# A change to a kernel

A Trainium2 kernel in Tile for eight cores. Each change is traced through the code before it is run; then its result is given, and at the end why.

## The inputs

From the reference program:

~~~python
D_MODEL = 2048
BATCH = 1
SEQ = 256
DEPTH = 1
CHUNK = 64
NORM_EPS = 1e-6
GDN_HEADS = 8
GDN_HEAD_DIM = 128
GDN_WIDTH = GDN_HEADS * GDN_HEAD_DIM
GDN_CONV = 4
ATT_HEADS = 8
ATT_HEAD_DIM = 128
ATT_WIDTH = ATT_HEADS * ATT_HEAD_DIM
ATT_LEFT_CHUNKS = 8
BAND = (ATT_LEFT_CHUNKS + 1) * CHUNK
REL_MAX = 256
REL_SIZE = REL_MAX + CHUNK
D_FF = 5504
IN_SPLIT = (GDN_WIDTH, GDN_WIDTH, GDN_WIDTH, GDN_WIDTH, GDN_HEADS, GDN_HEADS,
            ATT_WIDTH, ATT_WIDTH, ATT_WIDTH, D_MODEL, D_MODEL)
IN_WIDTH = sum(IN_SPLIT)
kernel_name = "hybrid_gdn_chunkattn_macaron_block"
_drawn_inputs = setup_float32
def setup_float32(seed: int = 0) -> dict:
    key = jax.random.key(0)
    ks = jax.random.split(key, 24)
    f32 = jnp.float32
    L = DEPTH
    nrm = lambda k, shape, fan_in: jax.random.normal(k, shape, f32) * (fan_in ** -0.5)
    gain = lambda k, shape: 1.0 + 0.02 * jax.random.normal(k, shape, f32)
    dt = jnp.exp(jax.random.uniform(ks[8], (L, GDN_HEADS), f32, math.log(1e-3), math.log(1e-1)))
    return {
        "x": jax.random.normal(ks[0], (BATCH, SEQ, D_MODEL), f32),
        "ffn1_norm": gain(ks[1], (L, D_MODEL)),
        "ffn1_w_gate": nrm(ks[2], (L, D_MODEL, D_FF), D_MODEL),
        "ffn1_w_up": nrm(ks[3], (L, D_MODEL, D_FF), D_MODEL),
        "ffn1_w_down": nrm(ks[4], (L, D_FF, D_MODEL), D_FF),
        "mix_norm": gain(ks[5], (L, D_MODEL)),
        "w_in": nrm(ks[6], (L, D_MODEL, IN_WIDTH), D_MODEL),
        "gdn_conv": nrm(ks[7], (L, GDN_CONV, 3 * GDN_WIDTH), GDN_CONV),
        "gdn_A_log": jnp.log(jax.random.uniform(ks[9], (L, GDN_HEADS), f32, 1.0, 16.0)),
        "gdn_dt_bias": dt + jnp.log(-jnp.expm1(-dt)),
        "gdn_out_norm": gain(ks[10], (L, GDN_HEAD_DIM)),
        "att_q_norm": gain(ks[11], (L, ATT_HEAD_DIM)),
        "att_k_norm": gain(ks[12], (L, ATT_HEAD_DIM)),
        "att_rel_bias": 0.1 * jax.random.normal(ks[13], (L, ATT_HEADS, REL_SIZE), f32),
        "w_branch_gdn": nrm(ks[14], (L, GDN_WIDTH, D_MODEL), GDN_WIDTH),
        "w_branch_att": nrm(ks[15], (L, ATT_WIDTH, D_MODEL), ATT_WIDTH),
        "w_out": nrm(ks[16], (L, D_MODEL, D_MODEL), D_MODEL),
        "ffn2_norm": gain(ks[17], (L, D_MODEL)),
        "ffn2_w_gate": nrm(ks[18], (L, D_MODEL, D_FF), D_MODEL),
        "ffn2_w_up": nrm(ks[19], (L, D_MODEL, D_FF), D_MODEL),
        "ffn2_w_down": nrm(ks[20], (L, D_FF, D_MODEL), D_FF),
    }
def setup_float32(seed=0):
    import zlib
    import numpy as np
    out = dict(_drawn_inputs(seed))
    spreads = {}
    factors = {'ffn1_norm': 5.903,
     'mix_norm': 5.132,
     'gdn_out_norm': 8.0,
     'att_q_norm': 8.0,
     'att_k_norm': 8.0,
     'att_rel_bias': 29.238,
     'ffn2_norm': 22.304}
    for name, (base, spread) in spreads.items():
        noise = np.random.default_rng([zlib.crc32(name.encode()), seed]).standard_normal(out[name].shape)
        drawn = base * np.exp(spread * noise) if base else spread * noise
        out[name] = __import__('jax').numpy.asarray(drawn.astype(out[name].dtype))
    for name, factor in factors.items():
        out[name] = (out[name] * factor).astype(out[name].dtype)
    return out
def setup_inputs():
    return {k: jnp.asarray(v).astype(jnp.bfloat16) for k, v in setup_float32(0).items()}
~~~

## The kernel

This version passes the check below. Parts that the changes do not touch are left out, as marked.

~~~python
import ml_dtypes
import numpy as np
import concourse.bass as bass
from concourse import mybir
F32 = mybir.dt.float32
BF = mybir.dt.bfloat16
H16 = mybir.dt.float16
ACT = mybir.ActivationFunctionType
OP = mybir.AluOpType
AX = mybir.AxisListType
ALL = ("core_a", "core_b", "hbm")
T = 256
EPS = 1e-6
NF = 5
TAIL = 48
def input_shard_spec():
    col = (None, None, ALL)
    return {
        "ffn1_w_gate": col, "ffn1_w_up": col, "ffn1_w_down": col,
        "ffn2_w_gate": col, "ffn2_w_up": col, "ffn2_w_down": col,
        "w_branch_gdn": col, "w_branch_att": col, "w_out": col,
        "mix_norm": (None, ALL), "ffn2_norm": (None, ALL),
        "gdn_A_log": (None, ALL), "gdn_dt_bias": (None, ALL),
        "att_rel_bias": (None, ALL, None),
    }
def _tables():
    sel = np.zeros((8, 128, 2), np.float32)
    for p in range(8):
        for r in range(8):
            sel[p, r * 16 + p, 0] = 1
            sel[p, r * 16 + 8 + p, 1] = 1
    return sel
def kernel(tc, ins, outs):
    nc = tc.nc
    PE, DVE, SC, GP, SP = nc.tensor, nc.vector, nc.scalar, nc.gpsimd, nc.sync
    G = [list(range(8))]
    out = outs[0]
    tsel = _tables()
    sel_d = nc.inline_tensor(tsel.reshape(8 * 128, 2).astype(ml_dtypes.bfloat16), name="sel_tab")
    pid = SP.partition_id()
    import contextlib
    with contextlib.ExitStack() as es:
        sb = es.enter_context(tc.sbuf_pool(name="sb", bufs=1))
        ps = es.enter_context(tc.psum_pool(name="ps", bufs=1))
        def S(shape, dt, name, tag=None, bufs=None):
            kw = {}
            if tag:
                kw["tag"] = tag
            if bufs:
                kw["bufs"] = bufs
            return sb.tile(shape, dt, name=name, **kw)
        cnt = [0]
        def acc():
            cnt[0] += 1
            return ps.tile([128, 2, T], F32, name=f"acc{cnt[0]}", tag="acc", bufs=4)
        def misc(shape=(128, 512), dt=F32):
            cnt[0] += 1
            return ps.tile(list(shape), dt, name=f"misc{cnt[0]}", tag="misc", bufs=3)
        def att(shape=(128, 512), dt=F32):
            cnt[0] += 1
            return ps.tile(list(shape), dt, name=f"att{cnt[0]}", tag="att", bufs=1)
        C = {"order": True}
        def pe(i):
            if C["order"]:
                dep(i, C.get("pe"), False)
                C["pe"] = i
            return i
        def mm(o, l, r, start, stop):
            return pe(PE.matmul(o, l, r, start=start, stop=stop))
        def mma(o, l, r, start, stop):
            return pe(PE.matmul(o, l, r, start=start, stop=stop, skip_group_check=True))
        def tr(o, i, ident):
            return pe(PE.transpose(o, i, ident))
        def dep(ins, on, sync=True):
            if on is not None:
                tc.add_manual_dep(ins.ins, on.ins.name, mybir.DependencyInfo(
                    mybir.DependencyClass.Sync if sync else mybir.DependencyClass.NoSync,
                    mybir.DependencyReason.DATA), reason="order")
        flight = []
        def load(dst, src, kb, on=None, window=2048, **kw):
            i = SP.dma_start(out=dst, in_=src, **kw)
            dep(i, on)
            tot = kb
            for j_, k_ in reversed(flight):
                if tot + k_ > window:
                    dep(i, j_)
                    break
                tot += k_
            flight.append((i, kb))
            return i
# ... lines 91 to 94 left out
        def load_x(q):
            SP.dma_start(out=xtt[:, :, q * 512:(q + 1) * 512],
                         in_=ins["x"][0, :, q * 512:(q + 1) * 512].rearrange("(t p) c -> p t c", p=128))
        load_x(0)
        SP.dma_start(out=n1r[:], in_=ins["ffn1_norm"][0, :].rearrange("(k p) -> k p", p=128))
        MC = [(0, 384), (384, 304)]
        def load_gu(pre, i, nm, on=None, split=4, window=2048):
            o, n = MC[i]
            w = S([128, 16, n], BF, f"{pre}{nm}{i}", tag=f"w{nm}{i}")
            k = 16 // split
            parts = []
            for q in range(split):
                parts.append(lambda on=on, q=q: load(w[:, q * k:(q + 1) * k, :], ins[f"{pre}_w_{nm}"][0, q * k * 128:(q + 1) * k * 128, o:o + n]
                                              .rearrange("(k p) c -> p k c", p=128), 4 * n // split, on, window))
            return w, parts
        def issue(parts):
            for f in parts:
                f()
        def load_d(pre, p, on=None, window=2048):
            v = ins[f"{pre}_w_down"][0].rearrange("(r f) c -> f r c", r=8)
            if p < NF:
                w = S([128, 8, 256], BF, f"{pre}dn{p}", tag=f"wdn{p}")
                load(w[:], v[p * 128:p * 128 + 128], 512, on, window)
                return w
            w = S([128, 3, 256], BF, f"{pre}dn{p}", tag=f"wdn{p}")
            vt = ins[f"{pre}_w_down"][0].rearrange("(r f) c -> r f c", r=8)
            for b in range(3):
                load(w[:, b, :], vt[:, 640 + b * 16:656 + b * 16, :], 64, on, window)
            return w
        K = {}
        def consts():
            SP.dma_start(out=nrow[0:2, :], in_=ins["mix_norm"][0, :].rearrange("(k p) -> k p", p=128))
            SP.dma_start(out=nrow[2:4, :], in_=ins["ffn2_norm"][0, :].rearrange("(k p) -> k p", p=128))
            for i, n in enumerate(("att_q_norm", "att_k_norm", "gdn_out_norm")):
                SP.dma_start(out=nrow[4 + i:5 + i, :], in_=ins[n][0:1, :])
            cwr = S([12, 128], BF, "cwr")
            for i in range(3):
                SP.dma_start(out=cwr[i * 4:i * 4 + 4, :], in_=ins["gdn_conv"][0, :, bass.ds(pid * 128 + i * 1024, 128)])
            wab = S([128, 2, 16], BF, "wab")
            SP.dma_start(out=wab[:], in_=ins["w_in"][0][bass.ds(pid * 256, 256), 4096:4112].rearrange("(k p) c -> p k c", p=128))
            K.update(cwr=cwr, wab=wab)
        def consts_late():
            alog = S([128, 1], BF, "alog")
            SP.dma_start(out=alog[:], in_=bass.AP(ins["gdn_A_log"], 0, [[0, 128], [1, 1]]), allow_slow_non_contiguous=True)
            dtb = S([128, 1], BF, "dtb")
            SP.dma_start(out=dtb[:], in_=bass.AP(ins["gdn_dt_bias"], 0, [[0, 128], [1, 1]]), allow_slow_non_contiguous=True)
            rel = ins["att_rel_bias"]
            Ha = S([128, 128], BF, "Ha")
            Hb = S([128, 128], BF, "Hb")
            GP.memset(Ha[:], -1e30)
            sel = S([128, 2], BF, "sel")
            K.update(sel=sel, alog=alog, dtb=dtb, Ha=Ha, Hb=Hb)
        def load_sel(on):
            dep(SP.dma_start(out=K["sel"][:], in_=sel_d[bass.ds(pid * 128, 128), :]), on)
        def consts_last(on):
            rel, Ha, Hb = ins["att_rel_bias"], K["Ha"], K["Hb"]
            dep(SP.dma_start(out=Hb[:], in_=bass.AP(rel, 64, [[1, 128], [1, 128]])), on)
            SP.dma_start(out=Ha[0:64, 64:128], in_=bass.AP(rel, 0, [[1, 64], [1, 64]]))
            SP.dma_start(out=Ha[64:128, :], in_=bass.AP(rel, 0, [[1, 64], [1, 128]]))
        wg1, wu1 = [], []
        for i in range(2):
            g_, gp_ = load_gu("ffn1", i, "gate", None, 4, 6144)
            u_, up_ = load_gu("ffn1", i, "up", None, 4, 6144)
            wg1.append(g_)
            wu1.append(u_)
            for q, (x_, y_) in enumerate(zip(gp_, up_)):
                issue([x_, y_])
                if i == 0 and q < 3:
                    load_x(q + 1)
        wd1 = [load_d("ffn1", p, None, 6144) for p in range(2)]
        consts()
        wd1 += [load_d("ffn1", 2, None, 6144), None, None, None]
        win = ins["w_in"][0]
        segs = {"gq": 0, "gk": 1024, "gv": 2048, "gz": 3072, "aq": 4112, "ak": 5136, "av": 6160}
        wi = {}
        def load_seg(n, on=None, half=None):
            if n not in wi:
                if n == "av":
                    pr = S([128, 2, 16, 128], BF, "wi_vz", tag="wi_vz")
                    wi["av"], wi["gz"] = pr[:, 0], pr[:, 1]
                else:
                    wi[n] = S([128, 16, 128], BF, "wi_" + n, tag="wi_" + n)
            ks = slice(0, 16) if half is None else slice(half * 4, half * 4 + 4)
            load(wi[n][:, ks, :], win[ks.start * 128:ks.stop * 128, bass.ds(pid * 128 + segs[n], 128)]
                 .rearrange("(k p) c -> p k c", p=128), 1024 if half is None else 256, on)
        def load_segj(n, j, r0, r1, on=None):
            if n not in wi:
                wi[n] = S([128, 16, 128], BF, "wi_" + n, tag="wi_" + n)
            load(wi[n][:].rearrange("p (r j) c -> p r j c", j=2)[:, r0:r1, j, :],
                 win[r0 * 256:r1 * 256, bass.ds(pid * 128 + segs[n], 128)]
                 .rearrange("(r j p) c -> p r j c", j=2, p=128)[:, :, j, :], (r1 - r0) * 64, on)
        def load_gate(n, o, parts=1):
            w = S([128, 16, 256], BF, "wi_" + n)
            m = 16 // parts
            for q in range(parts):
                load(w[:, q * m:(q + 1) * m, :], win[q * m * 128:(q + 1) * m * 128, bass.ds(pid * 256 + o, 256)]
                     .rearrange("(k p) c -> p k c", p=128), 1024 // parts)
            wi[n] = w
        wbr = {}
        def load_br(n, on=None):
            if not wbr:
                C["wbr"] = S([128, 2, 8, 256], BF, "wbr", tag="wup1")
            w = C["wbr"][:, len(wbr)]
            load(w, ins["w_branch_" + n][0].rearrange("(h p) c -> p h c", p=128), 512, on)
            wbr[n] = w
        idb = S([128, 128], BF, "idb")
        GP.memset(idb[:], 1.0)
        GP.affine_select(out=idb[:], in_=idb[:], pattern=[[-1, 128]], compare_op=OP.is_equal, fill=0.0, base=0,
                         channel_multiplier=1)
        idf_t = S([128, 128], F32, "idf")
        GP.tensor_copy(out=idf_t[:], in_=idb[:])
        idf = idf_t[:]
        epsc = S([128, 1], F32, "epsc")
        GP.memset(epsc[:], EPS)
        idh_t = S([128, 128], H16, "idh")
        GP.tensor_copy(out=idh_t[:], in_=idb[:])
        idh = idh_t[:]
        onesb = S([128, 128], BF, "onesb")
# ... lines 213 to 215 left out
        lnq = S([128, 1], F32, "lnq")
        GP.memset(lnq[:], float(-0.5 * np.log(128.0)))
        def split(hi, lo, src):
            DVE.tensor_copy(out=hi, in_=src)
            return DVE.tensor_tensor(out=lo, in0=src, in1=hi, op=OP.subtract)
        LN = lambda o, i, scale=1.0: sact(out=o, in_=i, func=ACT.Ln, bias=epsc[:], scale=scale)
        def rs(o, i, scale, tmp):
            LN(tmp, i, scale)
            return sact(out=o, in_=tmp, func=ACT.Exp, scale=-0.5)
        def sigmoid(v, src):
            sact(out=v, in_=src, func=ACT.Exp, scale=-1.0)
            sact(out=v, in_=v, func=ACT.Ln, bias=onesf[:, 0:1])
            sact(out=v, in_=v, func=ACT.Exp, scale=-1.0)
        tab = {"pre": None}
        def table(name, after=None):
            i = SC.preload_act_table_set(name)
            dep(i, after, False)
            tab["pre"] = i
        def sact(**kw):
            i = SC.activation(**kw)
            dep(i, tab["pre"], False)
            return i
        tn = ["L128", "L64", "U64", "L32", "U32", "Ld", "Ud", "caus", "J"]
        masks = S([128, len(tn), 128], BF, "masks")
        M = {n: masks[:, i, :] for i, n in enumerate(tn)}
        def make_masks():
            def asel(v, pattern, op, base, cm):
                GP.affine_select(out=v, in_=v, pattern=pattern, compare_op=op, fill=0.0, base=base, channel_multiplier=cm)
# ... lines 244 to 271 left out
        DVE.tensor_copy(out=n1f[:], in_=pn[:])
# ... lines 273 to 275 left out
        def x_part(kg):
            for c in range(2):
# ... lines 278 to 283 left out
                if c:
                    for k in range(2):
                        i = sact(out=hT[:, kt + k, :], in_=p[:, k, :], func=ACT.Copy, scale=n1f[:, kt + k:kt + k + 1])
                        dep(i, C.get("eva"), False)
                        C["eva"] = i
                else:
                    i = DVE.tensor_tensor(out=hT[:, kt:kt + 2, :], in0=p[:], op=OP.mult,
                                          in1=n1f[:, kt:kt + 2].unsqueeze(2).to_broadcast([128, 2, T]))
                    dep(i, C.get("evd"), False)
                    C["evd"] = i
        rbc1 = S([128, T], F32, "rbc1", tag="rbc13")
# ... lines 295 to 299 left out
        def x_sq(q):
            for t in range(2):
                i = sact(out=junk[:], in_=xtt[:, t, q * 512:(q + 1) * 512], func=ACT.Square, accum_out=ssq4[:, t, q:q + 1])
                dep(i, C.get("eva"), False)
                C["eva"] = i
        def x_stats():
            ssq0 = S([128, 2], F32, "ssq0")
            DVE.tensor_reduce(out=ssq0[:], in_=ssq4[:], axis=AX.X, op=OP.add)
            tm0 = S([128, 2], F32, "tm0")
            last_exp = rs(rs0[:], ssq0[:], 1.0 / 2048, tm0[:])
            split(rsh[:, 0], rsh[:, 1], rs0[:])
            GP.tensor_copy(out=xo[:], in_=xtt[:, :, bass.ds(GP.partition_id() * 256, 256)])
            table("silu_and_others", last_exp)
        def x_bcast():
            p = misc()
            for t in range(2):
                for s in range(2):
                    mma(p[:, t * 128:(t + 1) * 128], rsh[:, s, t:t + 1].to_broadcast([128, 128]), idb[:],
                        t == 0 and s == 0, s == 1)
            DVE.tensor_copy(out=rbc1[:], in_=p[:, 0:256])
        def ffn_up(pre, wg, wu, rhs_of, halves, rbc, cc, recvs, acts, after=None, mid=None):
            banks, started = {}, set()
            for gi_, ms in enumerate(((0, 1, 2), (3, 4, 5))):
# ... lines 323 to 325 left out
                def part(m, h, kts, xs=(0, 1)):
                    cs = slice(0, T) if h is None else slice(h * 128, (h + 1) * 128)
                    for kt in kts:
                        st = m not in started
                        started.add(m)
                        r = rhs_of(kt, h)
                        c = m % 3 * 128
                        if m < 5:
                            for x in xs:
                                C["part"] = mma(banks[m][:, x, cs], (wg, wu)[x][m // 3][:, kt, c:c + 128], r, st and x == 0,
                                                kt == 15)
                        else:
                            mma(banks[m][0:112, 0, cs], wt[:, kt, :], r, st, kt == 15)
                if gi_ == 1:
                    for q in range(4):
                        qs = slice(q * 4, q * 4 + 4)
                        for o_, w_ in ((0, wg), (64, wu)):
                            dep(DVE.tensor_copy(out=wt[:, qs, o_:o_ + 48], in_=w_[1][:, qs, 256:304]), C["evd"], False)
                if pre == "f1" and gi_ == 0:
                    for q in range(4):
                        for x in range(2):
                            for m in ms:
                                part(m, None, range(q * 4, q * 4 + 4), (x,))
                            if x == 0:
                                if q < 3:
                                    x_part(q + 1)
                                    if q > 0:
                                        x_sq(q - 1)
                                else:
                                    x_sq(2)
                                    x_sq(3)
# ... lines 357 to 366 left out
                elif gi_ == 1:
                    for m in ms:
                        part(m, None, range(16))
                else:
                    for h in (0, 1):
                        for ks in ((0, 2), (1, 3), (4, 6, 5, 7)) if h == 0 else (range(8),):
                            for m in ms:
                                part(m, h, ks)
# ... lines 375 to 381 left out
                    for m in ms:
                        part(m, 1, range(8, 16))
                if callable(cc):
                    cc, recvs, acts = cc()
                for m in ms:
                    n = 128 if m < 5 else TAIL
                    g = S([n, T], F32, pre + f"g{m}", tag="ffg", bufs=2)
                    u = S([n, T], F32, pre + f"u{m}", tag="ffu", bufs=2)
                    a = S([n, T], BF, pre + f"a{m}", tag=f"ffa{m}")
                    gp = banks[m][0:n, 0, :]
                    up, rb = (banks[m][:, 1, :], rbc) if m < 5 else (banks[m][64:112, 0, :], rbc[64:112])
                    DVE.tensor_tensor(out=g[:], in0=gp, in1=rbc[0:n], op=OP.mult)
                    C["silu"] = sact(out=g[:], in_=g[:], func=ACT.Silu)
                    DVE.tensor_tensor(out=u[:], in0=up, in1=rb, op=OP.mult)
                    C["evd"] = fin_ = DVE.tensor_tensor(out=a[:], in0=g[:], in1=u[:], op=OP.mult)
                    inc = cc.remote_dma_broadcast_einops(acts[m][:], a[:], remote_sem=recvs[m],
                                                         repeat="R p f -> S p R f" if m < 5 else
                                                         "R (b a) f -> S (R a) b f", sizes={"a": 16} if m == 5 else None)
                    cc.wait_inc(recvs[m], inc, acquire=[acts[m][:]])
                    if after:
                        after(m, fin_)
        def act_tiles(pre):
            return [S([128, 8 if m < 5 else 3, T], BF, f"{pre}act{m}", tag=f"act{m}") for m in range(6)]
        acts1 = act_tiles("f1")
        st1 = S([16, T], BF, "st1", tag="stx")
        abg = S([128, 2, T], BF, "abg", tag="abg")
        x1t = S([128, 2, 8, T], BF, "x1t")
        x1all = [x1t[:, j] for j in range(2)]
        @contextlib.contextmanager
        def coll(shared, n):
            with tc.collective(replica_groups=G, shared_outs=[s_[:] for s_ in shared], sems=n) as cc:
                C["cc"], C["s"] = cc, list(cc.sems)
                yield cc
        cs = es.enter_context(contextlib.ExitStack())
        def open_coll(shared, n):
            cs.close()
            return cs.enter_context(coll(shared, n))
        def send(dst, src, pat="R p f -> S p R f"):
            s = C["s"].pop()
            d = dst if isinstance(dst, bass.AP) else dst[:]
            inc = C["cc"].remote_dma_broadcast_einops(d, src if isinstance(src, bass.AP) else src[:], remote_sem=s, repeat=pat)
            C["cc"].wait_inc(s, inc, acquire=[d])
        wg2, wu2, wd2 = [None] * 2, [None] * 2, [None] * 6
        if True:
            cc = open_coll(acts1 + [x1t, st1, abg], 10)
            recvs = [C["s"].pop() for _ in range(6)]
            def after1(m, on):
                if m >= 3:
                    wd1[m] = load_d("ffn1", m, on, 2048)
                if m == 5:
                    load_segj("gk", 0, 0, 8)
                    load_segj("gq", 0, 0, 8)
            x_part(0)
            ffn_up("f1", wg1, wu1, lambda kt, h: hT[:, kt, :], [None], rbc1, cc, recvs, acts1, after1)
            consts_late()
            sel, alog, dtb, cwr, Ha, Hb, wab = [K[n] for n in ("sel", "alog", "dtb", "cwr", "Ha", "Hb", "wab")]
            table("natural_log_exp_and_others", C["silu"])
            pn = misc((128, 7), BF)
            tr(pn[:], nrow[:], idb[0:7, 0:7])
            nf = S([128, 7], F32, "nf")
            DVE.tensor_copy(out=nf[:], in_=pn[:])
            nmixf, nf2f = nf[:, 0:2], nf[:, 2:4]
            xoT = S([128, 2, T], F32, "xoT")
            p = misc((128, 2, T), BF)
            for j in range(2):
                for t in range(2):
                    tr(p[:, j, t * 128:(t + 1) * 128], xo[:, t, j * 128:(j + 1) * 128], idb[:])
            DVE.tensor_copy(out=xoT[:], in_=p[:])
            cwf = S([128, 3, 4], F32, "cwf")
            pcw = misc((128, 12), BF)
            tr(pcw[:], cwr[:], idb[0:12, 0:12])
            DVE.tensor_copy(out=cwf[:].rearrange("p s k -> p (s k)"), in_=pcw[:])
            yb = [acc(), acc()]
            for p, j in ((0, 0), (0, 1), (1, 0), (1, 1), (2, 0), (2, 1), (3, 0), (4, 0), (5, 0), (3, 1), (4, 1), (5, 1)):
                for r in range(8 if p < 5 else 3):
                    mma(yb[j][:, 0, :], wd1[p][:, r, j * 128:(j + 1) * 128], acts1[p][:, r, :],
                        p == 0 and r == 0, p == 5 and r == 2)
            dgt = S([128, 2048], BF, "dgt", tag="wdn0")
            dg = dgt[:].rearrange("p (a b) -> p a b", b=128)
            for s in range(3):
                for k in range(4):
                    DVE.tensor_scalar(out=dg[:, s * 4 + k, :], in0=idb[:], scalar1=cwf[:, s, k:k + 1], scalar2=None, op0=OP.mult)
            def keep_warm(n):
                p = att()
                for _ in range(n):
                    mm(p[:, 0:256], onesb[:], masks[:, 0:2, :], start=True, stop=True)
            def residual_send(pre, yb, coef, base, normf, xall, st, with_ab=None, after=None):
                xT = base
                wc = S([128, 2], F32, pre + "wc")
                DVE.tensor_scalar(out=wc[:], in0=normf, scalar1=coef, scalar2=None, op0=OP.mult)
                xw = [S([128, T], F32, pre + f"xw{j}", tag="ffg", bufs=2) for j in range(2)]
                for j in range(2):
                    DVE.tensor_scalar(out=xw[j][:], in0=base[:, j, :], scalar1=normf[:, j:j + 1], scalar2=None,
                                      op0=OP.mult)
                pay = [S([128, T], BF, pre + f"pay{j}", tag=f"pay{j}") for j in range(2)]
                sq = S([128, 2, T], BF, pre + "sq", tag="sq")
                sp_ps = misc()
                if with_ab is not None:
                    ab_ps = misc()
                for j in range(2):
                    pi = DVE.scalar_tensor_tensor(out=pay[j][:], in0=yb[j][:, 0, :], scalar=wc[:, j:j + 1],
                                                  in1=xw[j][:], op0=OP.mult, op1=OP.add)
                    send(xall[j], pay[j])
                    if j == 0:
                        load_segj("gk", 1, 0, 4, pi)
                    if j == 1:
                        load_segj("gk", 1, 4, 8, pi)
                        load_sel(pi)
                    DVE.scalar_tensor_tensor(out=xT[:, j, :], in0=yb[j][:, 0, :], scalar=coef, in1=base[:, j, :],
                                             op0=OP.mult, op1=OP.add)
                    sact(out=sq[:, j, :], in_=xT[:, j, :], func=ACT.Square)
                    if j == 1:
                        keep_warm(3)
                    mma(sp_ps[:, 0:256], onesb[:], sq[:, j, :], j == 0, j == 1)
                    if with_ab is not None:
                        mma(ab_ps[0:16, 0:256], with_ab[:, j, :], pay[j][:], j == 0, j == 1)
                ss = S([1, 2, T], BF, pre + "ss", tag="ss")
                split(ss[:, 0], ss[:, 1], sp_ps[0:1, 0:256])
                send(st, ss, "R p h f -> S (R h p) f")
                if with_ab is not None:
                    abp = S([16, 2, T], BF, pre + "abp")
                    pi = split(abp[:, 0], abp[:, 1], ab_ps[0:16, 0:256])
                    send(abg, abp, "R p h f -> S (R p) h f")
                between()
                if after:
                    after(1, pi)
                return xT
            def stats(st, rbc, on):
                p = misc()
                dep(mm(p[:, 0:256], onesb[0:16, :], st, start=True, stop=True), on, False)
                C["exp"] = rs(rbc, p[:, 0:256], 1.0 / 2048, rbc)
            def stats_col(pre, st):
                p = misc()
                for t in range(2):
                    mm(p[:, t:t + 1], st[:, t * 128:(t + 1) * 128], onesb[0:16, 0:1], start=True, stop=True)
                tm = S([128, 2], F32, pre + "tm")
                rc = S([128, 2], F32, pre + "rc")
                rs(rc[:], p[:, 0:2], 1.0 / 2048, tm[:])
                return rc
            def after_x1(j, on):
                load_segj("gq", 1, 0, 4, on)
                load_segj("gq", 1, 4, 8, on)
                consts_last(on)
                load_gate("ga", 9232, 4)
                load_seg("aq")
            bA, bB = acc(), acc()
            def between():
                for r in range(8):
                    mma(bA[:, 0, :], wi["gk"][:, 2 * r, :], x1all[0][:, r, :], r == 0, False)
                for r in range(8):
                    mma(bB[:, 0, :], wi["gq"][:, 2 * r, :], x1all[0][:, r, :], r == 0, False)
            x1T = residual_send("x1", yb, 0.5, xoT, nmixf, x1all, st1, wab, after_x1)
            for n in ("ak", "av", "gv", "gz"):
                load_seg(n)
            load_gate("gg", 7184)
            wo = S([128, 16, 256], BF, "wo")
            load_br("att")
            load_br("gdn")
            def load_wo(k0, k1, on=None):
                load(wo[:, k0:k1, :], ins["w_out"][0][k0 * 128:k1 * 128].rearrange("(k p) c -> p k c", p=128), (k1 - k0) * 64, on)
            load_wo(0, 12)
            g0, g0p = load_gu("ffn2", 0, "gate", None, 8, 2048)
            u0, u0p = load_gu("ffn2", 0, "up", None, 8, 2048)
            wg2[0], wu2[0] = g0, u0
            opened = set()
            H = [slice(0, 128), slice(128, 256)]
            def first(bank):
                st = bank.name not in opened
                opened.add(bank.name)
                return st
            def proj(bank, h, w, j, rs_=range(8)):
                for r in rs_:
                    mma(bank[:, h, :], w[:, 2 * r + j, :], x1all[j][:, r, :], first(bank), j == 1 and r == 7)
            def projv(bank, h, w, j, t):
                for r in range(8):
                    mma(bank[:, h, H[t]], x1all[j][:, r, H[t]], w[:, 2 * r + j, :], first(bank), j == 1 and r == 7)
            units, done = [], set()
            def unit(name, size, fn):
                units.append((name, size, fn))
            def fill(n):
                while n > 0 and units:
                    name, size, fn = units.pop(0)
                    fn()
                    done.add(name)
                    n -= size
            def need(name):
                while name not in done:
                    assert units, name
                    fill(1)
            B = {}
            def bank(n):
                if n not in B:
                    B[n] = acc()
                return B[n]
            def proj_units(n, bn, h):
                for j in range(2):
                    for x in range(2):
                        unit(f"{n}{j}{x}", 4, lambda j=j, x=x: proj(bank(bn), h, wi[n], j, range(4 * x, 4 * x + 4)))
            AR = {}
            dsz = {F32: 4, BF: 2, H16: 2}
            def arena(name, tag, nbytes):
                AR[name] = [S([128, nbytes // 2], BF, "ar_" + name, tag=tag), 0, nbytes]
            def V(name, dt, *shape):
                if name not in AR:
                    arena(name, "wi_" + name, 4096)
                t_, o, cap = AR[name]
                n = int(np.prod(shape))
                nb = n * dsz[dt]
                assert o + nb <= cap, (name, o, nb, cap)
                AR[name][1] = o + nb
                v = t_[:, o // 2:(o + nb) // 2]
                if dt is not BF:
                    v = v.bitcast(dt)
                if len(shape) == 2:
                    v = v.rearrange("p (a b) -> p a b", b=shape[1])
                elif len(shape) == 3:
                    v = v.rearrange("p (a b c) -> p a b c", b=shape[1], c=shape[2])
                return v
            T_ = {}
            def att_norm():
                aqk = V("gq", F32, 2, 256)
                DVE.tensor_tensor(out=aqk, in0=B["C"][:], in1=rbc2[:].unsqueeze(1).to_broadcast([128, 2, T]), op=OP.mult)
                arn = V("gq", BF, 1024)
                asq = arn[:, 0:512]
                sact(out=asq, in_=aqk.rearrange("p s t -> p (s t)"), func=ACT.Square)
                T_.update(aqk=aqk, asq=asq, arn=arn.bitcast(F32).rearrange("p (s t) -> p s t", s=2))
            def att_norm2():
# ... lines 609 to 615 left out
                DVE.tensor_copy(out=wqf[:, 1:2], in_=nf[:, 5:6])
                aqh = V("gk", H16, 2, 256)
                for s in range(2):
                    DVE.scalar_tensor_tensor(out=aqh[:, s, :], in0=T_["aqk"][:, s, :], scalar=wqf[:, s:s + 1],
                                             in1=arn[:, s, :], op0=OP.mult, op1=OP.mult)
                T_["aqh"] = aqh
            def att_v():
                vtok = S([128, 2, 128], H16, "vtok", tag="ffa3")
                for t in range(2):
                    DVE.tensor_scalar(out=vtok[:, t, :], in0=B["A"][:, 1, H[t]], scalar1=rc2[:, t:t + 1],
                                      scalar2=None, op0=OP.mult)
                T_["vtok"] = vtok
            def att_scores():
# ... lines 629 to 637 left out
                for qt in range(2):
                    nm = S([128, 1], F32, f"nm{qt}")
                    DVE.tensor_reduce(out=nm[:], in_=sc[qt], axis=AX.X, op=OP.max, negate=True)
                    l = S([128, 1], F32, f"l{qt}")
                    pr = V("gk", F32, (qt + 1) * 128)
                    sact(out=pr, in_=sc[qt], func=ACT.Exp, bias=nm[:], accum_out=l[:])
                    DVE.reciprocal(out=l[:], in_=l[:])
# ... lines 645 to 647 left out
            def att_tr():
                pt = att((128, 3, 128), H16)
                for i, (qt, kb) in enumerate(((0, 0), (1, 0), (1, 1))):
                    tr(pt[:, i, :], T_["prb"][qt][:, H[kb]], idh)
                PT = S([128, 3, 128], H16, "PT")
                DVE.tensor_copy(out=PT[:], in_=pt[:])
                T_["PT"] = PT
            def att_out():
                vtok, PT = T_["vtok"], T_["PT"]
                p = att()
                mma(p[:, 0:128], vtok[:, 0, :], PT[:, 0, :], True, True)
                mma(p[:, 128:256], vtok[:, 0, :], PT[:, 1, :], False, False)
                mma(p[:, 128:256], vtok[:, 1, :], PT[:, 2, :], False, True)
                oatt = S([128, T], BF, "oatt", tag="ffa0")
                i = DVE.tensor_copy(out=oatt[:], in_=p[:, 0:256])
                send(oatt_all, oatt)
                load_wo(12, 16, i)
            def z_gate():
                zf = V("gv", F32, 256)
                i = DVE.tensor_tensor(out=zf, in0=B["D"][:, 0, :], in1=rbc2[:], op=OP.mult)
                ze = V("gv", F32, 256)
                sigmoid(ze, zf)
                DVE.scalar_tensor_tensor(out=zf, in0=zf, scalar=nf[:, 6:7], in1=ze, op0=OP.mult, op1=OP.mult)
                T_["zf"] = zf
            def gate_mm(h, n, c, j):
                b = bank("G" + n)[:].rearrange("p a (b t) -> p (a b) t", t=128)
                s = 2 * h + c
                for r in range(8):
                    mma(b[:, s, :], wi[n][:, 2 * r + j, c * 128:c * 128 + 128], x1all[j][:, r, H[h]], first(bank("G" + n)),
                        j == 1 and r == 7)
            gates = {}
            def gate_fin(n, h):
                s_ = V("aq", F32, 2, 128)
                DVE.tensor_tensor(out=s_, in0=B["G" + n][:, :, H[h]] if n == "ga" else
                                  B["G" + n][:, h, :].rearrange("p (b t) -> p b t", t=128),
                                  in1=rbc2[:, H[h]].unsqueeze(1).to_broadcast([128, 2, 128]), op=OP.mult)
                sigmoid(s_, s_)
                gates[n, h] = s_
            def ga_part(c, q):
                b = bank("Gga")
                for r in (2 * q, 2 * q + 1):
                    for j in range(2):
                        mma(b[:, c, :], wi["ga"][:, 2 * r + j, c * 128:c * 128 + 128], x1all[j][:, r, :], first(b),
                            j == 1 and r == 7)
            proj_units("gq", "B", 0)
# ... lines 693 to 698 left out
            for j in range(2):
                for t in range(2):
                    unit(f"av{j}{t}", 4, lambda j=j, t=t: projv(bank("A"), 1, wi["av"], j, t))
            unit("A3", 0, att_v)
            proj_units("gv", "B", 1)
            unit("ga0", 0, lambda: gate_fin("ga", 0))
            proj_units("gz", "D", 0)
            for h in range(2):
                for c in range(2):
                    for j in range(2):
                        unit(f"gg{h}{c}{j}", 4, lambda h=h, c=c, j=j: gate_mm(h, "gg", c, j))
            for n_, b_, z_, f_ in (("A2", "av11", 2, att_norm2), ("A4", "gz00", 3, att_scores), ("A5", "gz11", 2, att_tr),
                                   ("A6", "gg001", 2, att_out), ("z", "gg001", 0, z_gate)):
                units.insert([u[0] for u in units].index(b_), (n_, z_, f_))
            B["A"] = bA
            opened.add(bA.name)
            B["B"] = bB
            opened.add(bB.name)
            for n_ in ("gq00", "gq01"):
                assert units.pop(0)[0] == n_
                done.add(n_)
            proj(bA, 0, wi["gk"], 1)
            rbc2 = S([128, T], F32, "rbc2")
            stats(st1[:], rbc2[:], None)
            for i in range(6):
                arena(f"s{i}", f"act{i}", 4096)
            arena("big", "big8a", 8192)
            nA = S([128, 1], F32, "nA")
            sact(out=nA[:], in_=alog[:], func=ACT.Exp)
            bsct = S([128, 2048], BF, "bsct", tag="wdn1")
            bscf = bsct[:]
            xp = bscf[:, 0:3 * (4 + T)].rearrange("p (s t) -> p s t", s=3)
            DVE.memset(xp[:, :, 0:4], 0.0)
            y = {}
            cps = {}
            src = {"q": (0, "B", 0), "k": (1, "A", 0), "v": (2, "B", 1)}
            def conv_in(n):
                s, b, h = src[n]
                DVE.tensor_tensor(out=xp[:, s, 4:4 + T], in0=B[b][:, h, :], in1=rbc2[:], op=OP.mult)
            def conv(n):
                s = src[n][0]
                cps[n] = misc()
                o = cps[n][:, 0:256]
                for k in range(4):
                    mma(o, dg[:, s * 4 + k, :], xp[:, s, k + 1:k + 1 + T], k == 0, k == 3)
            def silu(n):
                o = cps[n][:, 0:256]
                e = V("big", F32, 256)
                sigmoid(e, o)
                y[n] = V("s3", H16, 256)
                DVE.tensor_tensor(out=y[n], in0=e, in1=o, op=OP.mult)
            qk = {}
            sqs = bscf[:, 784:784 + 512]
            def l2sq(n):
                sq_ = sqs[:, 0:256] if n == "k" else sqs[:, 256:512]
                sact(out=sq_, in_=y[n], func=ACT.Square)
                return sq_
            def l2n(n, sq_):
                p = misc()
                mm(p[:, 0:256], onesb[:], sq_, start=True, stop=True)
                rn = V("big", F32, 256)
                LN(rn, p[:, 0:256])
                if n == "q":
                    sact(out=rn, in_=rn, func=ACT.Exp, scale=-0.5, bias=lnq[:])
                else:
                    sact(out=rn, in_=rn, func=ACT.Exp, scale=-0.5)
                qk[n] = V("s3", H16, 256)
                DVE.tensor_tensor(out=qk[n], in0=y[n], in1=rn, op=OP.mult)
            conv_in("k")
            rc2 = stats_col("s1", st1)
            psm = misc()
            need("gq01")
            for t in range(2):
                for s in range(2):
                    mma(psm[:, t * 2:t * 2 + 2], abg[:, s, t * 128:(t + 1) * 128], sel[:], t == 0 and s == 0, s == 1)
            oatt_all = S([128, 8, T], BF, "oatt_all", tag="of0")
            ogdn_all = S([128, 2, 8, 128], BF, "ogdn_all", tag="of1")
            mall = S([128, 2, 8, 2, 128], BF, "mall", tag="wgate1")
            x2all = S([128, 2, 8, 2, 128], BF, "x2all", tag="xa")
            st2 = S([16, 2, 128], BF, "st2", tag="stx")
            open_coll([oatt_all, ogdn_all, mall, x2all, st2], 12)
            need("gq10")
            conv("k")
            abc = S([128, 2, 2], F32, "abc")
            for t in range(2):
                DVE.tensor_scalar(out=abc[:, :, t], in0=psm[:, t * 2:t * 2 + 2], scalar1=rc2[:, t:t + 1], scalar2=None, op0=OP.mult)
            af, bfv = abc[:, 0, :], abc[:, 1, :]
            zz = S([128, 2], F32, "zz")
            DVE.tensor_scalar(out=zz[:], in0=af, scalar1=dtb[:, 0:1], scalar2=None, op0=OP.add)
            za = S([128, 2], F32, "za")
            DVE.scalar_tensor_tensor(out=za[:], in0=zz[:], scalar=-1.0, in1=zz[:], op0=OP.mult, op1=OP.max)
            sact(out=za[:], in_=za[:], func=ACT.Exp, scale=-1.0)
            sact(out=za[:], in_=za[:], func=ACT.Ln, bias=onesf[:, 0:1])
            gneg = S([128, 2], F32, "gneg")
            DVE.scalar_tensor_tensor(out=gneg[:], in0=zz[:], scalar=0.0, in1=za[:], op0=OP.max, op1=OP.add)
            gc = S([128, 2], F32, "gc")
            DVE.tensor_scalar(out=gc[:], in0=gneg[:], scalar1=nA[:, 0:1], scalar2=-1.0, op0=OP.mult, op1=OP.mult)
# ... lines 796 to 802 left out
            U = M["caus"]
# ... lines 804 to 825 left out
            E = V("s0", H16, 2, 128)
            sact(out=E, in_=d32, func=ACT.Exp, scale=-1.0)
            bU = V("s1", H16, 2, 128)
            DVE.tensor_tensor(out=bU, in0=pgB, in1=bc2(M["Ud"]), op=OP.mult)
            bL = V("s1", H16, 2, 128)
            for t in range(2):
                DVE.tensor_scalar(out=bL[:, t, :], in0=M["Ld"], scalar1=beta[:, t:t + 1], scalar2=None, op0=OP.mult)
            EM, Lm = {}, {}
            for o, a_ in (("L", bL), ("U", bU)):
                EM[o + "d"] = V("s1", H16, 2, 128)
                DVE.tensor_tensor(out=EM[o + "d"], in0=a_, in1=E, op=OP.mult)
            fill(8)
# ... lines 838 to 851 left out
            PW = [V("s4", H16, 2, 2, 128) for _ in range(2)]
            XX = [V("s4", H16, 2, 2, 128) for _ in range(2)]
# ... lines 854 to 864 left out
            def lm(n):
                for o, a_ in (("L", eL), ("U", eT)):
                    if n + o == "128U":
                        continue
                    EM[o + n] = V("s1" if n != "64" else "s0", H16, 2, 128)
                    GP.tensor_tensor(out=EM[o + n], in0=a_, in1=bc2(M[o + n]), op=OP.mult)
                    Lm[o + n] = V("s5", H16, 2, 128)
                    GP.tensor_tensor(out=Lm[o + n], in0=kks, in1=EM[o + n], op=OP.mult)
            def prod(lev, lhs, rhs):
                p = misc()
                pv = p[:].rearrange("p (s t i) -> p s t i", s=2, t=2)
                for sd in range(2):
                    for t in range(2):
                        mm(pv[:, sd, t], lhs[:, 1 - sd, t], rhs[:, sd, t], start=True, stop=True)
                return pv
            def power(lev):
                pv = prod(lev, PW[lev % 2], PW[lev % 2])
                for sd in range(2):
                    if lev == 0 and sd == 1:
                        DVE.tensor_copy(out=PW[(lev + 1) % 2][:, sd], in_=pv[:, sd])
                    else:
                        SC.copy(out=PW[(lev + 1) % 2][:, sd], in_=pv[:, sd])
            def accum(lev):
                pv = prod(lev, PW[lev % 2], XX[(lev + 1) % 2])
                DVE.tensor_tensor(out=XX[lev % 2], in0=pv, in1=XX[(lev + 1) % 2], op=OP.add)
# ... lines 890 to 917 left out
            for n in ("32", "64", "128"):
                last = n == "128"
                X = V("big", H16, 2, 128)
# ... lines 921 to 925 left out
                if not last:
                    Y = V("big", H16, 2, 128)
# ... lines 928 to 992 left out
            HT = V("s5", H16, 128)
# ... lines 994 to 1003 left out
            def gdn_out(h):
                sact(out=osq[:, H[h]], in_=po[h][:, 0:128], func=ACT.Square)
                DVE.tensor_tensor(out=oz[:, H[h]], in0=po[h][:, 0:128], in1=zf[:, H[h]], op=OP.mult)
            def gdn_out2(h):
                pn2 = misc()
                mm(pn2[:, 0:128], onesb[:], osq[:, H[h]], start=True, stop=True)
                rs(orn[:, H[h]], pn2[:, 0:128], 1.0 / 128, orn[:, H[h]])
                i = DVE.tensor_tensor(out=og[h][:], in0=oz[:, H[h]], in1=orn[:, H[h]], op=OP.mult)
                send(ogdn_all[:, h], og[h])
                return i
# ... lines 1014 to 1029 left out
        def br_att(h):
            t1[h] = V("ak", F32, 2, 128)
            b = acc()
            for j in range(2):
                for r in range(8):
                    mma(b[:, j, 0:128], wbr["att"][:, r, j * 128:(j + 1) * 128], oatt_all[:, r, H[h]], first(b), r == 7)
            DVE.tensor_tensor(out=t1[h], in0=b[:, :, 0:128], in1=gates["ga", h], op=OP.mult)
        def br_gdn(h):
            t_ = V("ak", F32, 2, 128)
            for j in range(2):
                b = acc()
                for r in range(8):
                    mma(b[:, 0, 0:128], wbr["gdn"][:, r, j * 128:(j + 1) * 128], ogdn_all[:, h, r, :], r == 0, r == 7)
                DVE.tensor_tensor(out=t_[:, j], in0=b[:, 0, 0:128], in1=gates["gg", h][:, j], op=OP.mult)
                i = DVE.tensor_tensor(out=mg[h][:, j], in0=t_[:, j], in1=t1[h][:, j], op=OP.add)
                send(mall[:, h, :, j, :], mg[h][:, j])
            return i
# ... lines 1047 to 1063 left out
            def x2_tok(t):
                p = misc()
                pv = p[:, 0:256].rearrange("p (j c) -> p j c", j=2)
                for j in range(2):
                    tr(pv[:, j, :], x2T[:, j, H[t]], idf)
                DVE.tensor_copy(out=x2k[:, t], in_=pv)
# ... lines 1070 to 1100 left out
            def x2_ss(h):
                sp_ps = misc()
                for j in range(2):
                    mma(sp_ps[:, 0:128], onesb[:], sqh[h][:, j, :], j == 0, j == 1)
                ss = S([1, 2, 128], BF, f"x2ss{h}", tag=f"ss{h}")
                split(ss[:, 0], ss[:, 1], sp_ps[0:1, 0:128])
                send(st2[:, h, :], ss, "R p s f -> S (R s p) f")
# ... lines 1108 to 1115 left out
            def rhs2(kt, h):
                return x2all[:, :, kt // 2, kt % 2, :] if h is None else x2all[:, h, kt // 2, kt % 2, :]
            def mid(on, m):
                if m < 2:
                    x2_ss(m)
                    return
                stats(st2[:].rearrange("r h t -> r (h t)"), rbc3[:], on)
                table("silu_and_others", C["exp"])
            fin = S([128, 2, 2048], BF, "fin", tag="wi_vz")
            acts2 = act_tiles("f2")
            def second():
                cc = open_coll(acts2 + [fin], 9)
                return cc, [C["s"].pop() for _ in range(6)], acts2
# ... lines 1129 to 1155 left out
~~~

## The check

Each version is built for the chip and then run in the instruction-level simulator with its race detector on. The run must end, and the outputs must be finite and agree with the reference within bounds. A version can fail by a data race, a semaphore race, a deadlock, NaN or inf, wrong values, a read of memory that it has not written, or a refusal by the build. The simulator fills memory that was never written with NaN and refuses most reads of bytes that still belong to an earlier tile. Tile gives a tile its slot at its first write; tiles of one tag take their slots in the order in which the code first writes them, while other ready work may be reordered; a deadlock over slots is found when the kernel is built.

## Change 1, to the kernel above

~~~diff
--- before.py
+++ after.py
@@ -23,20 +23,11 @@
         "gdn_A_log": (None, ALL), "gdn_dt_bias": (None, ALL),
         "att_rel_bias": (None, ALL, None),
     }
-def _tables():
-    sel = np.zeros((8, 128, 2), np.float32)
-    for p in range(8):
-        for r in range(8):
-            sel[p, r * 16 + p, 0] = 1
-            sel[p, r * 16 + 8 + p, 1] = 1
-    return sel
 def kernel(tc, ins, outs):
     nc = tc.nc
     PE, DVE, SC, GP, SP = nc.tensor, nc.vector, nc.scalar, nc.gpsimd, nc.sync
     G = [list(range(8))]
     out = outs[0]
-    tsel = _tables()
-    sel_d = nc.inline_tensor(tsel.reshape(8 * 128, 2).astype(ml_dtypes.bfloat16), name="sel_tab")
     pid = SP.partition_id()
     import contextlib
     with contextlib.ExitStack() as es:
@@ -142,10 +133,10 @@
             Ha = S([128, 128], BF, "Ha")
             Hb = S([128, 128], BF, "Hb")
             GP.memset(Ha[:], -1e30)
-            sel = S([128, 2], BF, "sel")
+            sel = S([16, 2], BF, "sel")
+            with nc.allow_low_precision("one-hot rows"):
+                DVE.tensor_reduce(out=sel[:], in_=idb[0:16, 0:16].rearrange("p (r a) -> p a r", a=2), axis=AX.X, op=OP.add)
             K.update(sel=sel, alog=alog, dtb=dtb, Ha=Ha, Hb=Hb)
-        def load_sel(on):
-            dep(SP.dma_start(out=K["sel"][:], in_=sel_d[bass.ds(pid * 128, 128), :]), on)
         def consts_last(on):
             rel, Ha, Hb = ins["att_rel_bias"], K["Ha"], K["Hb"]
             dep(SP.dma_start(out=Hb[:], in_=bass.AP(rel, 64, [[1, 128], [1, 128]])), on)
@@ -404,7 +395,7 @@
             return [S([128, 8 if m < 5 else 3, T], BF, f"{pre}act{m}", tag=f"act{m}") for m in range(6)]
         acts1 = act_tiles("f1")
         st1 = S([16, T], BF, "st1", tag="stx")
-        abg = S([128, 2, T], BF, "abg", tag="abg")
+        abg = S([16, 2, T], BF, "abg", tag="abg")
         x1t = S([128, 2, 8, T], BF, "x1t")
         x1all = [x1t[:, j] for j in range(2)]
         @contextlib.contextmanager
@@ -416,10 +407,11 @@
         def open_coll(shared, n):
             cs.close()
             return cs.enter_context(coll(shared, n))
-        def send(dst, src, pat="R p f -> S p R f"):
+        def send(dst, src, pat="R p f -> S p R f", rearrange=None):
             s = C["s"].pop()
             d = dst if isinstance(dst, bass.AP) else dst[:]
-            inc = C["cc"].remote_dma_broadcast_einops(d, src if isinstance(src, bass.AP) else src[:], remote_sem=s, repeat=pat)
+            inc = C["cc"].remote_dma_broadcast_einops(d, src if isinstance(src, bass.AP) else src[:], remote_sem=s,
+                                                      **(dict(rearrange=rearrange) if rearrange else dict(repeat=pat)))
             C["cc"].wait_inc(s, inc, acquire=[d])
         wg2, wu2, wd2 = [None] * 2, [None] * 2, [None] * 6
         if True:
@@ -486,7 +478,6 @@
                         load_segj("gk", 1, 0, 4, pi)
                     if j == 1:
                         load_segj("gk", 1, 4, 8, pi)
-                        load_sel(pi)
                     DVE.scalar_tensor_tensor(out=xT[:, j, :], in0=yb[j][:, 0, :], scalar=coef, in1=base[:, j, :],
                                              op0=OP.mult, op1=OP.add)
                     sact(out=sq[:, j, :], in_=xT[:, j, :], func=ACT.Square)
@@ -494,14 +485,14 @@
                         keep_warm(3)
                     mma(sp_ps[:, 0:256], onesb[:], sq[:, j, :], j == 0, j == 1)
                     if with_ab is not None:
-                        mma(ab_ps[0:16, 0:256], with_ab[:, j, :], pay[j][:], j == 0, j == 1)
+                        mma(ab_ps[0:16, 0:256], with_ab[:, j, :].rearrange("p (a s) -> p s a", a=2), pay[j][:], j == 0, j == 1)
                 ss = S([1, 2, T], BF, pre + "ss", tag="ss")
                 split(ss[:, 0], ss[:, 1], sp_ps[0:1, 0:256])
                 send(st, ss, "R p h f -> S (R h p) f")
                 if with_ab is not None:
                     abp = S([16, 2, T], BF, pre + "abp")
                     pi = split(abp[:, 0], abp[:, 1], ab_ps[0:16, 0:256])
-                    send(abg, abp, "R p h f -> S (R p) h f")
+                    send(abg, abp, rearrange="R (S a) h f -> S (R a) h f")
                 between()
                 if after:
                     after(1, pi)
@@ -717,9 +708,10 @@
             for n_ in ("gq00", "gq01"):
                 assert units.pop(0)[0] == n_
                 done.add(n_)
-            proj(bA, 0, wi["gk"], 1)
             rbc2 = S([128, T], F32, "rbc2")
             stats(st1[:], rbc2[:], None)
+            rc2 = stats_col("s1", st1)
+            proj(bA, 0, wi["gk"], 1)
             for i in range(6):
                 arena(f"s{i}", f"act{i}", 4096)
             arena("big", "big8a", 8192)
@@ -765,7 +757,6 @@
                 qk[n] = V("s3", H16, 256)
                 DVE.tensor_tensor(out=qk[n], in0=y[n], in1=rn, op=OP.mult)
             conv_in("k")
-            rc2 = stats_col("s1", st1)
             psm = misc()
             need("gq01")
             for t in range(2):
~~~

### Trace

1. Hunks in order.
   - `_tables`, `tsel` and `sel_d` go, so the DRAM table is gone.
   - `sel` shrinks from [128, 2] to [16, 2] and is written by a VectorE reduction of `idb`. `load_sel` is removed.
   - `abg` shrinks from 128 to 16 partitions.
   - `send` gains a `rearrange` argument.
   - The `load_sel(pi)` call is removed.
   - The `ab_ps` stationary operand is permuted.
   - The `abg` send becomes a per-destination exchange.
   - `stats_col` moves before `proj(bA, 0, wi["gk"], 1)`, and its old call goes.

2. Remaining readers of removed names. `tsel`, `sel_d` and `load_sel` are used only in removed lines. `K["sel"]` is still set by `K.update(sel=sel, ...)`, and the tuple `sel, alog, dtb, ...` reads it after `consts_late()`. The removed SP DMA carried a dependency on `pi`, which only delayed that DMA. It was not entered in `flight`, so the window arithmetic of `load` does not shift. The unused `ml_dtypes` import is harmless.

3. What does the new `sel` hold? `idb[0:16, 0:16].rearrange("p (r a) -> p a r", a=2)` has shape [16, 2, 8], where element (p, a, r) is idb[p, 2r+a]. The innermost axis X is r.
   - Row 0: a=0, r=0 gives 1, so the row is (1, 0).
   - Row 7: 7 = 2*3+1, so the row is (0, 1).
   - Row 15: r=7, a=1, so the row is (0, 1).

   Hence sel[p, a] = 1 exactly when p mod 2 = a. `idb` is written by the `memset` and `affine_select` on GP near the start, long before `consts_late()`, and Tile tracks that read. The output is [16, 2], matching the reduced shape. It is SBUF to SBUF on VectorE along the free axis, which the engine can do. The bf16 output stands inside `nc.allow_low_precision`, and sums of one 1 and seven 0s are exact.

4. Row order of the projection. `IN_SPLIT` puts four widths of 1024 first, so columns 4096:4112 are eight of the first gate and then eight of the second, index a*8+s. `with_ab[:, j, :].rearrange("p (a s) -> p s a", a=2)` is [128, 8, 2] with element steps 1 and 8. Flattened, output row 2s+a takes column 8a+s: row 0 is column 0, row 1 is column 8, row 7 is column 11, row 15 is column 15. That gives 16 rows, matching `ab_ps[0:16, 0:256]`.

   Is this a legal stationary operand? The partition comes from dim 0, and the two later dims are element steps inside one partition's row, which is the form the Trainium skill's SBUF page gives for an operand (a start and step/count pairs). Offsets stay within the 16-element row. The printed code has multi-dimensional moving operands such as `masks[:, 0:2, :]`, but no printed stationary operand has two free dims, so a shape check in the builder remains a small residual risk.

5. The exchange. `abp` is [16, 2, 256], written by `split` over all 16 rows, so no unwritten byte is sent. In `"R (S a) h f -> S (R a) h f"`, with S = R = 8, a = 16/8 = 2.
   - Core 0 sends rows 0:2 to core 0, rows 6:8 to core 3 and rows 14:16 to core 7, placing each at its own rows 2R:2R+2.
   - On receiver 3, rows 0:2 come from core 0, rows 6:8 from itself, rows 14:16 from core 7.

   All 16 rows of `abg` are covered, by eight disjoint pairs. The `h f` part is unchanged at 512 elements. The keyword's handling is the builder's; the pattern's sizes agree with both tiles.

6. Could the semaphore count be wrong now that each receiver takes less data? `send` passes the returned `inc` of this very call to `C["cc"].wait_inc(s, inc, acquire=[d])`, so no constant written for the old pattern survives. Pops: six `recvs`, two payloads, `st`, `abg` make 10, equal to the 10 in `open_coll(acts1 + [x1t, st1, abg], 10)`. Each receive has its own semaphore.

7. The consumer: `mma(psm[:, t * 2:t * 2 + 2], abg[:, s, t * 128:(t + 1) * 128], sel[:], ...)`. Stationary is [16, 128], moving is [16, 2], both starting at partition 0, so the contraction is 16. The result at (token, a) is the sum over R of row 2R+a, hi plus lo through s = 0, 1. The old table chose rows r*16+p and r*16+8+p for core p, that is the sum over r of gate a for head p. The values are the same sum, possibly in a different fp32 order.

   Bits: start at t=0, s=0 clears the bank; t=0, s=1 adds; t=1, s=0 meets clear bits on columns 2:4 and overwrites; t=1, s=1 adds. Output covers 128 partitions, so every quadrant is cleared.

8. `stats_col` moved. It reads `st1`, `onesb` and `epsc`, all defined earlier; it is itself defined before this place. `rc2` is set before its readers `att_v` and `abc`. Does the `misc` rotation change? `proj`, `arena` and `conv_in` allocate no `misc`, so the sequence remains `sp_ps`, `ab_ps`, stats, stats_col, `psm`, conv. With three buffers stats_col takes the slot of `sp_ps`, whose last read is the `split` into `ss`, already ahead of the send that `st1` requires. `psm` needs the `ab_ps` slot, freed by the split into `abp`.

9. Does the new TensorE order form a cycle? `pe` chains stats, two stats_col matmuls, then `proj`. The first three wait for `st1` from all cores. Each core's `st1` send follows `sp_ps` and `split`, none of which uses `proj`. `between()` precedes and needs only x1all[0]. So the wait costs time and closes no cycle.

   In bank terms `bA` has an open group from `between()`, while stats_col writes its own `misc` bank, so its `start=True` clears nothing of `bA`. `opened.add(bA.name)` still precedes `proj`, so `first(bA)` is false and half 0 keeps accumulating. Inside stats_col, the second start clears bits of column 0 but not data, and nothing accumulates there afterwards.

10. ScalarE and VectorE neighbours. The two extra-early `rs` activations use Ln and Exp, which `table("natural_log_exp_and_others", ...)` covers, and `sact` orders them after it. `s1tm` and `s1rc` are separate names, written before they are read. Space only shrinks per partition; `sel` and `abg` keep their bytes per row.

11. Weighing. No race, stale read, cycle or value change was found. The riskiest new access is the per-destination write of `abg`; it is closed by `"R (S a) h f -> S (R a) h f"` covering all 16 rows and by `wait_inc(s, inc, acquire=[d])`. What remains is a possible builder refusal of the two-dimensional stationary operand or of the `rearrange` form, which no printed line supports. The forecast is a pass.

Verdict before the run: it passes the check (chance of passing: 83 in 100).

### Result

The version was refused by the build.

~~~text
AssertionError: matmul: the stationary operand (lhsT) lowers to [[32, 128], [1, 8], [8, 2]], which must be a [K, M] pattern with exactly one free dimension (got 3 dims including the partition dim); slice or rearrange lhsT so its free dims merge (the compiler back end: "RHS AP can only have one free dimension")
~~~

## Trying a fix

The message refuses the stationary operand of the `ab_ps` matmul. In `[[32, 128], [1, 8], [8, 2]]`, 32 is the row of `wab` ([128, 2, 16]), and the change's `with_ab[:, j, :].rearrange("p (a s) -> p s a", a=2)` gives eight elements at step 1 and two at step 8. The inner step 8 with the outer step 1 cannot merge into one free dimension, which a stationary operand must have. Step 4 left this open as a residual risk. With the exchange and `sel` kept as they are and the weights kept as the stationary operand, a repair can supply 16 evenly stepped weights per partition in the order 2s+a, because the exchange and `sel` rely on that row order. Copying `wab` once on VectorE into a permuted tile does so; permuting in the load would make its last dimension non-contiguous. No other printed stationary operand has two free dimensions.

~~~diff
--- before.py
+++ after.py
@@ -428,4 +428,7 @@
             consts_late()
             sel, alog, dtb, cwr, Ha, Hb, wab = [K[n] for n in ("sel", "alog", "dtb", "cwr", "Ha", "Hb", "wab")]
+            wabp = S([128, 2, 16], BF, "wabp", tag="ss")
+            DVE.tensor_copy(out=wabp[:].rearrange("p k (s a) -> p k s a", a=2),
+                            in_=wab[:].rearrange("p k (a s) -> p k s a", a=2))
             table("natural_log_exp_and_others", C["silu"])
             pn = misc((128, 7), BF)
@@ -486,5 +489,5 @@
                     mma(sp_ps[:, 0:256], onesb[:], sq[:, j, :], j == 0, j == 1)
                     if with_ab is not None:
-                        mma(ab_ps[0:16, 0:256], with_ab[:, j, :].rearrange("p (a s) -> p s a", a=2), pay[j][:], j == 0, j == 1)
+                        mma(ab_ps[0:16, 0:256], with_ab[:, j, :], pay[j][:], j == 0, j == 1)
                 ss = S([1, 2, T], BF, pre + "ss", tag="ss")
                 split(ss[:, 0], ss[:, 1], sp_ps[0:1, 0:256])
@@ -522,5 +525,5 @@
                 for r in range(8):
                     mma(bB[:, 0, :], wi["gq"][:, 2 * r, :], x1all[0][:, r, :], r == 0, False)
-            x1T = residual_send("x1", yb, 0.5, xoT, nmixf, x1all, st1, wab, after_x1)
+            x1T = residual_send("x1", yb, 0.5, xoT, nmixf, x1all, st1, wabp, after_x1)
             for n in ("ak", "av", "gv", "gz"):
                 load_seg(n)
~~~

`wabp[:, j, :]` is one run of 16 elements, and element 2s+a holds column 8a+s, so the operand is legal and the rows keep their order. The tile takes the `ss` slot, so no space is added; `ss` then waits for the `ab_ps` matmuls, which do not need `ss`, so no cycle arises. The remaining risk is that the builder refuses the `rearrange` exchange, which the first fault stopped it from reaching. Chance of passing: 84 in 100.

The patched version passed the check.

The run confirms that a plain slice of a permuted copy is accepted and that the `rearrange` exchange builds and gives right values; the patched version was not run on a chip. The patch cures the fault and keeps the whole change. It gives up an overlap: through the shared tag, the `split` into `ss` waits for the `ab_ps` matmuls, which a separate tag would avoid. The `stats_col` move was not tested alone.

## Why change 1 failed

The deciding rule comes from the message: a stationary operand must be a [K, M] pattern with exactly one free dimension. Two free dims, each with a count above 1, merge into one only where the outer step equals the inner step times its count. Here that product is 16 and the outer step is 1, so the view cannot be passed. The kernel before the change passed the plain slice of `wab`, whose single run of 16 already met the rule.

On a chip. The build refuses this version, so no program exists and nothing reaches a chip.

The trace in hindsight. Step 4 went wrong. It worked out the right steps (1 and 8) and asked the right question, then answered it with "the form the Trainium skill's SBUF page gives for an operand". That was assumed to cover a stationary operand without a check against that operand's own limit.

Step 4 itself noted that "no printed stationary operand has two free dims"; step 11 then set the risk aside as one "which no printed line supports". The printed code gave a cue: where `mma` takes a stationary operand it is one run or one broadcast step, as in `rsh[:, s, t:t + 1].to_broadcast([128, 128])`, while the two-dim view `masks[:, 0:2, :]` stands on the moving side. Even that view is weak evidence, because its dims merge (outer step 128 equals 1 * 128).

The trace named no second fault. Its closings of the exchange (step 5), the counts (step 6) and the `stats_col` move (steps 8 and 9) agree with the patched version, which keeps those lines and passed. One harmless slip is in step 10: "Space only shrinks per partition" is not so, since fewer partitions leave the bytes of `sel` and `abg` in each partition unchanged, as the rest of that sentence says. Another is in step 3: the words "sums of one 1 and seven 0s" fit only the entries of `sel` that are 1; the other half are sums of eight 0s, which are exact too.

To carry over. When a change permutes the columns of a matmul's stationary operand with a view, write out its step/count pairs and check that the free dims merge into one; if they do not, the view cannot be passed as it stands, and a permuted copy in SBUF made first, as in the repair, is one cure.
